# A change to a kernel

A Trainium2 kernel in raw Bass. Each change is traced through the code before it is run; then its result is given, and at the end why.

## The inputs

From the reference program:

~~~python
D_MODEL = 1024
BATCH = 1
SEQ = 2048
DEPTH = 1
ATTN_HEADS = 8
ATTN_KV_HEADS = 2
ATTN_HEAD_DIM = 64
ATTN_GROUP = ATTN_HEADS // ATTN_KV_HEADS
WINDOW = 128
ATTN_BLOCK = 128
ROT_DIM = ATTN_HEAD_DIM // 4
ROPE_THETA = 500000.0
ATTN_Q_WIDTH = ATTN_HEADS * ATTN_HEAD_DIM
ATTN_KV_WIDTH = ATTN_KV_HEADS * ATTN_HEAD_DIM
DN_HEADS = 4
DN_KEY_DIM = 128
DN_VAL_DIM = 128
DN_CONV = 4
DN_CHUNK = 64
DN_K_WIDTH = DN_HEADS * DN_KEY_DIM
DN_V_WIDTH = DN_HEADS * DN_VAL_DIM
DN_CONV_DIM = 2 * DN_K_WIDTH + DN_V_WIDTH
MIX_WIDTH = ATTN_Q_WIDTH + DN_V_WIDTH
FFN_HIDDEN = ((-(-8 * D_MODEL // 3) + 255) // 256) * 256
NORM_EPS = 1e-6
IN_SPLIT_SIZES = (ATTN_Q_WIDTH, ATTN_KV_WIDTH, ATTN_KV_WIDTH, DN_CONV_DIM,
                  DN_HEADS, DN_HEADS, DN_V_WIDTH, D_MODEL, D_MODEL)
IN_WIDTH = sum(IN_SPLIT_SIZES)
kernel_name = "hybrid_swa_sink_gdn_swiglu_adaln"
F32 = jnp.float32
_drawn_inputs = setup_inputs
def setup_inputs(seed: int = 0) -> dict:
    key = jax.random.key(seed)
    ks = jax.random.split(key, 24)
    D = D_MODEL
    def nrm(k, shape, fan_in):
        return jax.random.normal(k, shape, F32) * (fan_in ** -0.5)
    def gain(k, shape):
        return 1.0 + 0.02 * jax.random.normal(k, shape, F32)
    x = jax.random.normal(ks[0], (BATCH, SEQ, D), F32)
    c = jax.random.normal(ks[1], (BATCH, D), F32)
    offset = jax.random.randint(ks[2], (BATCH, 1), 0, 4096, dtype=jnp.int32)
    positions = offset + jnp.arange(SEQ, dtype=jnp.int32)[None, :]
    dt = jnp.exp(jax.random.uniform(ks[13], (DEPTH, DN_HEADS), F32,
                                    jnp.log(0.001), jnp.log(0.1)))
    return {
        "x": x,
        "c": c,
        "positions": positions,
        "ada_w": nrm(ks[3], (DEPTH, D, 6 * D), D),
        "ada_b": 0.01 * jax.random.normal(ks[4], (DEPTH, 6 * D), F32),
        "norm1_g": gain(ks[5], (DEPTH, D)),
        "w_in": nrm(ks[6], (DEPTH, D, IN_WIDTH), D),
        "conv_w": nrm(ks[7], (DEPTH, DN_CONV, 1, DN_CONV_DIM), DN_CONV),
        "q_norm_g": gain(ks[8], (DEPTH, ATTN_HEAD_DIM)),
        "k_norm_g": gain(ks[9], (DEPTH, ATTN_HEAD_DIM)),
        "sinks": 0.5 * jax.random.normal(ks[10], (DEPTH, ATTN_HEADS), F32),
        "a_log": jnp.log(jax.random.uniform(ks[11], (DEPTH, DN_HEADS), F32, 1.0, 16.0)),
        "dt_bias": dt + jnp.log(-jnp.expm1(-dt)),
        "dn_norm_g": gain(ks[12], (DEPTH, DN_VAL_DIM)),
        "w_branch": nrm(ks[14], (DEPTH, MIX_WIDTH, D), ATTN_Q_WIDTH),
        "w_out": nrm(ks[15], (DEPTH, D, D), D),
        "norm2_g": gain(ks[16], (DEPTH, D)),
        "w_gate_up": nrm(ks[17], (DEPTH, D, 2 * FFN_HIDDEN), D),
        "w_down": nrm(ks[18], (DEPTH, FFN_HIDDEN, D), FFN_HIDDEN),
    }
def setup_inputs(seed=0):
    import zlib
    import numpy as np
    out = dict(_drawn_inputs(seed))
    spreads = {}
    factors = {'ada_b': 3.852,
     'norm1_g': 6.297,
     'q_norm_g': 36.043,
     'k_norm_g': 33.046,
     'sinks': 200.0,
     'dn_norm_g': 22.564,
     'norm2_g': 15.323}
    for name, (base, spread) in spreads.items():
        noise = np.random.default_rng([zlib.crc32(name.encode()), seed]).standard_normal(out[name].shape)
        drawn = base * np.exp(spread * noise) if base else spread * noise
        out[name] = __import__('jax').numpy.asarray(drawn.astype(out[name].dtype))
    for name, factor in factors.items():
        out[name] = (out[name] * factor).astype(out[name].dtype)
    return out
~~~

## The kernel

This version passes the check below. Parts that the changes do not touch are left out, as marked.

~~~python
import concourse.bass as bass
from concourse import mybir
import numpy as np
P = 128
D = 1024
SEQ = 2048
HEADS, KV_HEADS, HEAD_DIM = 8, 2, 64
GROUP = HEADS // KV_HEADS
ROT = HEAD_DIM // 4
THETA = 500000.0
DN_HEADS, DN_DIM, TAPS = 4, 128, 4
FFN = 2816
# ... lines 13 to 19 left out
DNT = 3 * DN_HEADS
# ... lines 21 to 34 left out
U_DN = 0
U_AT = U_DN + DNT
U_Z = U_AT + 2 * (ATW // 256)
U_GATE = U_Z + 4
U_BRANCH = U_GATE + 2 * KD
U_OUT = U_BRANCH + KD
U_PER = U_OUT + 8
RING = 3
assert U_PER % RING == 0
UW = 1024
# ... lines 45 to 52 left out
assert J_PER % 4 == 0
# ... lines 54 to 58 left out
def rank_of(which):
    return which - sum(w < which for w in N_OUT.values())
def adds_of(which):
    return KD - 2 if which in N_OUT.values() else KD - 1
def adds_before(which):
    return sum(adds_of(i) for i in range(which))
# ... lines 65 to 68 left out
J_BOTH = J_BA + 2
def sequence():
    units, banks = [], []
    for b in range(NB):
        units += [(U_DN + c, "third bank" if c == 2 else "bank") for c in range(DNT)]
        banks += ["A"] * (2 + DNT + J_BRANCH - J_AT) + ["V"] * (J_PER - J_BRANCH)
        for i in range(3):
            units += [(U_AT + 2 * i, "half"), (U_AT + 2 * i + 1, "two banks")]
        units += [(U_Z + h, "bank") for h in range(DN_HEADS)]
        units += [(U_GATE + i, "bank") for i in range(2 * KD)] + [(U_BRANCH + i, "two banks") for i in range(KD)]
        units += [(U_OUT + i, "bank") for i in range(8)]
    assert len(units) == NB * U_PER and len(banks) == NB * J_PER
    return units, banks
UNITS, BANKS = sequence()
def emptied(b, j, who):
    return BANKS[:b * J_PER + j].count(who)
def last_uses():
    found, j, halves = [], 0, 0
    for _, kind in UNITS:
        if kind == "half":
            halves += 1
            found.append(("half", halves))
        else:
            j += {"bank": 1, "two banks": 2, "third bank": 3}[kind]
# ... lines 93 to 98 stand in the diff
ADA_SUMS = (4, 5, 6, 7, 8, 9, 10, 11)
ADA_BUFFER = (0, 1, 2, 3, 0, 1, 0, 1, 0, 1, 0, 1)
ADA_LANDED = (16, 16, 16, 16, 48, 48, 80, 80, 112, 112, 144, 144)
ADA_BANK = (2, 3, 2, 3, 2, 2, 2, 2, 2, 2, 2, 2)
ADA_ISSUE = {4: (0,), 6: (1,), 18: (2,), 20: (3,)}
def gate_order():
    order = [(i, p) for p in (1, 2) for i in range(2)] + [(2, 1), (2, 2)]
    order += [(1, 5), (0, 5)] + [(i, p) for p in (6, 3, 7, 4) for i in range(2)]
    for i in range(2, NFT):
        order += [(i, 5)] + ([(i, 2)] if i > 2 else []) + [(i, 6), (i, 3), (i, 7)]
        if i + 1 < NFT:
            order.append((i + 1, 1))
        order.append((i, 4))
    return order
GATE_ORDER = gate_order()
GATE_AT = {step: n for n, step in enumerate(GATE_ORDER)}
N_GATE = len(GATE_ORDER)
DOWN_PRODUCTS = (1, 2, 6, 5, 7, 3, 4)
DOWN_ORDER = [(p, kk) for p in DOWN_PRODUCTS for kk in range(NPAIR)]
N_DOWN_STEPS = len(DOWN_ORDER)
N_STEPS = N_GATE + N_DOWN_STEPS
assert N_GATE == 7 * NFT and N_STEPS == 231
SUMMED = [p in (3, 5, 6, 7) for _, p in GATE_ORDER] + [p in (3, 6, 7) for p, _ in DOWN_ORDER]
N_SUMS = sum(SUMMED)
# ... lines 123 to 125 left out
def sums_upto(n):
    return sum(SUMMED[:n + 1])
# ... lines 128 to 142 left out
class Signal:
    def __init__(self, sem, per, before=0):
        self.sem, self.per, self.before = sem, per, before
    def at(self, b, n):
        return b * self.per + (self.before + n)
def layer_program(nc, x, cond, pos, ada_w, ada_bc, g1, g2, qkg, sinks, a_log, dt_bias, conv_w,
# ... lines 149 to 154 left out
    def at(name, shape, dt, offset):
        t = nc.alloc_sbuf_tensor_at(name, shape, dt, offset=offset)
        return t, offset + -(-int(np.prod(shape[1:])) * size[dt] // 32) * 32
# ... lines 158 to 160 left out
    w_raw = [sb(f"w_raw{s}", [P, UW]) for s in range(RING)]
    w_hi = [sb(f"w_hi{s}", [P, UW], fp32r) for s in range(RING)]
    w_lo = [sb(f"w_lo{s}", [P, UW], fp32r) for s in range(RING)]
# ... lines 164 to 199 left out
    raw_last, o = at("raw_last", [P, UW], fp32, place_z)
# ... lines 201 to 256 left out
    assert o <= zone1 + 3 * WQ
# ... lines 258 to 264 left out
    assert o <= zone5 - 2 * KD * BLK * 4
# ... lines 266 to 270 left out
    assert o <= top[0]
    td_raw = [at(f"td_raw{k}", [P, BLK], fp32, start + 2048 * k)[0] for k in range(6)]
    place_hi = start + RING * UW * 4
    place_lo = place_hi + RING * UW * 4
    fw_both, _ = at("fw_both", [P, 2, RING * UW], fp32r, place_hi)
# ... lines 276 to 310 left out
    nea = sb("nea", [P, DN_HEADS])
    al = sb("al", [P, DN_HEADS])
    snk = sb("snk", [P, HEADS])
    TH = [P, NT, DN_HEADS]
    g_e, g_b, g_nb, g_a, g_y, g_l, g_c, g_r, g_g, g_egc, g_dl, g_ed, g_ngc, g_negc, g_br, g_nbr, g_qe = [
        sb(f"g_{n}", TH) for n in ("e", "b", "nb", "a", "y", "l", "c", "r", "g", "egc", "dl", "ed", "ngc", "negc", "br",
                                   "nbr", "qe")]
    gcs = sb("gcs", [P, 2, NT, DN_HEADS])
    a_ss, a_rs = sb("a_ss", [P, HEADS + KV_HEADS]), sb("a_rs", [P, HEADS + KV_HEADS])
    a_mx, a_sm = sb("a_mx", [P, HEADS]), sb("a_sm", [P, HEADS])
    d_ss, d_rt = sb("d_ss", [P, 2 * DN_HEADS]), sb("d_rt", [P, DN_HEADS])
    d_rk = sb("d_rk", [P, DN_HEADS])
    o_ss, o_rs = sb("o_ss", [P, DN_HEADS]), sb("o_rs", [P, DN_HEADS])
    n_ss, n_rs = sb("n_ss", [P, NT]), sb("n_rs", [P, NT])
    d_bias = sb("d_bias", [P, 4])
    w_sa1 = sb("w_sa1", [P, FW])
    w_sa = (w_sa0, w_sa1)
    NPOS = SEQ // P
    pos_i, o = at("pos_i", [P, NPOS], i32, place_pos)
    pos_f, o = at("pos_f", [P, NPOS], fp32, o)
    ang, o = at("ang", [P, NPOS, ROT // 2], fp32, o)
    turn, o = at("turn", [P, NPOS, ROT // 2], fp32, o)
    ang_r, o = at("ang_r", [P, NPOS, ROT // 2], fp32, o)
    park_nt, park_at, park_kd, park_vr, image_t, image_u = [
# ... lines 335 to 340 stand in the diff
    mb = nc.alloc_psum_tensor("mb", [P, 4 * 512], fp32)
    def slot(b, u):
        return (b * U_PER + u) % RING
    def bank(j):
        return gb[:, (j % 4) * 512:(j % 4) * 512 + 512]
    def pair(j):
        return gb[:, (j % 4) * 512:(j % 4) * 512 + 1024].rearrange("p (t n) -> p t n", t=NT)
    def m(i, heads=4):
        return mb[:, i * 512:i * 512 + heads * P].rearrange("p (h n) -> p h n", h=heads)
    def ada_bank(turn):
        return mb[:, ADA_BANK[turn] * 512:ADA_BANK[turn] * 512 + 512]
    def ada_total(turn):
        return ada_sum[:, turn % 3, :]
    def halves(old):
        return mb[:, 0:1024].rearrange("p (b w n) -> p b w n", b=2, w=4)[:, :, 2 * old:2 * old + 2, :]
    def by_parity(ap):
        return ap.rearrange("p (a b) n -> p b a n", b=2)
    def heads_of(t):
        return slice(t * DN_HEADS, (t + 1) * DN_HEADS)
    def base_blocks(ap, n):
        return ap[n * BASE:(n + 1) * BASE, :, n * BASE:(n + 1) * BASE].rearrange("r q c -> q r c")
    def chain(c):
        return m(2) if c < 2 else m(1)
    def block_of(ap, r, c, n):
# ... lines 365 to 369 left out
    def sig(name, per, before=0):
        return Signal(nc.alloc_semaphore(name), per, before)
    w_loaded = [nc.alloc_semaphore(f"w_loaded{s}") for s in range(RING)]
# ... lines 373 to 380 left out
    def gate_raw(b, v):
        return raw_last if v % 4 == 3 else w_raw[(U_PER * (b + 1) + v % 4) % RING]
    def raw_loads(v):
        return 16 * (v // 4 + 1 + (v % 4 == 1))
    def part_slot(b, n):
        r = n + W_AHEAD
        return 2 * ((U_PER * (b + 1) + r // 2 - 1) % RING) + r % 2
# ... lines 388 to 405 left out
    w_high = sig("w_high", U_PER)
    w_ready = sig("w_ready", U_PER, RING)
# ... lines 408 to 413 left out
    n_added, n_stat, n_ms, n_pow, n_spread = [
        nc.alloc_semaphore(f"n_{s}") for s in ("added", "stat", "ms", "pow", "spread")]
# ... lines 416 to 429 left out
    tok_turned, d_sq, d_ssq, d_root, vr_ready, kd_ready, masked, gram, decays, f_ready, q_decayed = [
        sig(s, NT) for s in ("tok_turned", "d_sq", "d_ssq", "d_root", "vr_ready", "kd_ready", "masked", "gram", "decays",
                             "f_ready", "q_decayed")]
    parked = [sig(f"parked{k}", 128) for k in range(2)]
    gathered, imaged_t, imaged_u, first_t, first_u = [
        sig(s, 16 * NBASE) for s in ("gathered", "imaged_t", "imaged_u", "first_t", "first_u")]
    begun, inverted, transposed = sig("begun", 1), sig("inverted", 1), sig("transposed", 1)
    summed = sig("summed", 2 * NT)
    tri_loaded = [sig(f"tri_loaded{k}", 96) for k in range(2)]
    vr_loaded, ak_loaded = sig("vr_loaded", 64), sig("ak_loaded", 128)
    x_prod, x_ready, y_prod, t_merged, ks_prod, r_ready, x2_prod, x2_ready, up_prod, u_merged = [
        sig(s, NT) for s in ("x_prod", "x_ready", "y_prod", "t_merged", "ks_prod", "r_ready", "x2_prod", "x2_ready",
                             "up_prod", "u_merged")]
    z_prod, v_ready, kv_prod, s_ready = (sig("z_prod", NT), sig("v_ready", NT), sig("kv_prod", NT), sig("s_ready", NT, 1))
    o_sq, o_ssq, o_rstd, o_ready, o_turned, dn_saved = [
        sig(s, NT) for s in ("o_sq", "o_ssq", "o_rstd", "o_ready", "o_turned", "dn_saved")]
    oT_high, oT_ready = sig("oT_high", 2), sig("oT_ready", 2)
    gate_open, mg_full, mg_high, mg_ready = [sig(s, KD) for s in ("gate_open", "mg_full", "mg_high", "mg_ready")]
    p_sum, p_high, p_ready, p_used = (sig("p_sum", N_SUMS), sig("p_high", N_STEPS), sig("p_ready", N_STEPS),
                                      sig("p_used", N_STEPS))
    gate_acts, gate_sums = sig("gate_acts", len(ACT_TASKS)), sig("gate_sums", len(SUM_TASKS))
    spill_ready = sig("spill_ready", NPAIR)
    tk_raw, tp_raw, tk_high, tk_ready = sig("tk_raw", 8), sig("tp_raw", 8), sig("tk_high", 20), sig("tk_ready", 20)
    raw_in = [nc.alloc_semaphore(f"raw_in{k}") for k in range(6)]
# ... lines 454 to 463 stand in the diff
        nc.alloc_semaphore(s) for s in ("consts_in", "cond_in", "pool_set", "pos_in", "picks_set", "picks_summed", "w_ba_in")]
    ada_in = [nc.alloc_semaphore(f"ada_in{k}") for k in range(4)]
    c_silu, ada_rows, ada_kept, ada_done, ada_prod, ada_read, ang_done, sin_done, nea_exp = [
        nc.alloc_semaphore(s) for s in ("c_silu", "ada_rows", "ada_kept", "ada_done", "ada_prod", "ada_read", "ang_done",
                                        "sin_done", "nea_exp")]
    zeroed = nc.alloc_semaphore("zeroed")
    ada_half = [nc.alloc_semaphore(f"ada_half{k}") for k in range(4)]
    x_half = nc.alloc_semaphore("x_half")
    alone = nc.alloc_semaphore("alone")
    N_CONSTS, N_COND = 6, 4
    wq_first = [Signal(ada_half[k], 16, 16) for k in range(3)]
    wq_in = {1: Signal(ada_half[3], 48, 16), 2: Signal(x_half, 48, 16), 3: Signal(pos_in, 48, 16)}
    xd_in = [Signal(ada_in[k], 16, (144, 144, 16, 16)[k]) for k in range(4)]
# ... lines 477 to 484 stand in the diff
        eng.wait_ge(signal.sem, value)
        eng.sem_inc(alone, 1)
    x_t = x.rearrange("b k p n -> b p k n")
    out_t = out.rearrange("b k p n -> b p k n")
    with nc.Block() as block:
        @block.sync
        def _(sp):
            first_half, last_half = slice(0, 4), slice(4, 8)
            def load_piece(turn):
                k = ADA_BUFFER[turn]
                sp.dma_start(ada_buf[k][:, first_half, :], ada_w[ADA_PIECE[turn]][:, first_half, :]
                             ).then_inc(ada_half[turn] if turn < ADA_FIRST else ada_in[k], 16)
                sp.dma_start(ada_buf[k][:, last_half, :], ada_w[ADA_PIECE[turn]][:, last_half, :]).then_inc(ada_in[k], 16)
            def load_unit_at_once(u):
                sp.dma_start(w_raw[u][:, :], wstream[u]).then_inc(w_loaded[u], 16)
            load_piece(0)
            for s in (w_ready, full, half_done, silu_done, stored, s_ready):
                sp.sem_inc(s.sem, s.before)
            sp.dma_start(xs[:, first_half, :], x_t[0, :, first_half, :]).then_inc(x_half, 16)
            sp.dma_start(xs[:, last_half, :], x_t[0, :, last_half, :]).then_inc(x_loaded, 16)
            load_piece(1)
            load_unit_at_once(0)
            load_unit_at_once(1)
            load_piece(2)
            load_piece(3)
# ... lines 510 to 517 stand in the diff
                if former and former[-1] in ADA_ROWS:
                    sp.wait_ge(ada_rows, ADA_ROWS.index(former[-1]) + 1)
                elif former:
                    sp.wait_ge(ada_done, ADA_SUMS.index(former[-1]) + 1)
                if turn in (8, 9):
                    sp.wait_ge(v_evac, emptied(0, J_OUT, "V"))
                load_piece(turn)
            for dst, src in ((gains, qkg), (taps, conv_w), (dng, dn_g)):
                sp.dma_start(dst[:], src).then_inc(consts_in, 16)
            for dst, src in ((snk, sinks), (al, a_log), (dtb, dt_bias)):
                sp.dma_start(dst[:, :], src.to_broadcast([P, src.shape[1]])).then_inc(consts_in, 16)
            def clear_images():
                sp.wait_ge(pool_set, 1)
                for t in range(NT):
                    for image in (image_t, image_u):
                        sp.dma_start(image[:, heads_of(t), :], state[:, :, :]).then_inc(zeroed, 16)
            def park(b, t):
                sp.wait_ge(f_ready.sem, f_ready.at(b, t + 1))
                for kept, staged in ((park_nt, st_nt), (park_at, st_at), (park_kd, st_kd), (park_vr, st_vr)):
                    sp.dma_start(kept[:, heads_of(t), :], staged[t % 2][:, :, :]).then_inc(parked[t % 2].sem, 16)
            def gather(b):
                for k in range(2):
                    sp.wait_ge(parked[k].sem, parked[k].at(b, 128))
                for n in range(NBASE):
                    sp.dma_start(nt_c[n * NC:(n + 1) * NC, :, :], base_blocks(park_nt, n)).then_inc(gathered.sem, 16)
# ... lines 543 to 573 left out
            for b in range(NB):
                for u in range(U_PER):
# ... lines 576 to 600 left out
                    if u == U_OUT + 5:
# ... lines 602 to 616 left out
                        clear_images()
                    if b == 2 and u < RING:
                        sp.wait_ge(t_ready.sem, t_ready.at(0, (73, 75, 77)[u]))
                    if b or u >= RING:
                        load_unit(b, u)
                if b % 2 == 0:
                    continue
                be = b // 2
                def load_raw(v, tile=None):
                    sp.dma_start(gate_raw(b, v)[:, :], wgate[v if tile is None else tile]).then_inc(f_loaded[v % 4].sem, 16)
                def store_hidden(q):
                    sp.wait_ge(spill_ready.sem, spill_ready.at(be, q + 1))
                    sp.dma_start(park_t[be][q], spill[:, 0:7, :]).then_inc(spilled.sem, 16)
                def load_parts(n):
                    k = part_slot(b, n)
                    if n < PARTS:
                        sp.wait_ge(full.sem, full.at(b, J_OUT + (6, 7, 7, 8, 8, 6)[n]))
                    else:
                        sp.wait_ge(p_used.sem, p_used.at(be, n - PARTS + 1))
                    if n == 0:
                        for done in range(PARTS):
                            sp.wait_ge(parts_out[done].sem, parts_out[done].at(0, 16 * len(uses[done])))
                    sp.dma_start(fw_both[:, :, k * FW:k * FW + FW].bitcast(fp32), park_w[n]).then_inc(parts_in[k].sem, 16)
                if be == 0:
# ... lines 641 to 647 stand in the diff
                                sp.wait_ge(p_ready.sem, p_ready.at(be, GATE_AT[i - 2, 4 if v % 2 else 7] + 1))
                            load_raw(v, 4 if v == 1 else v)
                        if i == 1:
                            sp.wait_ge(p_ready.sem, p_ready.at(be, GATE_AT[2, 2] + 1))
                            load_raw(1)
                        if i % 2 and i >= 3:
                            q = i // 2 - 1
                            sp.wait_ge(spill_ready.sem, spill_ready.at(be, q + 1))
                            sp.dma_start(park_t[be][q], spill[:, 0:7, :]).then_inc(spilled.sem, 16)
                if be:
                    for n in range(N_GATE):
                        load_parts(n)
                        for q in range(NPAIR - 1):
                            if n == GATE_AT[2 * q + 1, 4] + 8:
                                store_hidden(q)
                    for k in range(PARTS):
                        sp.wait_ge(parts_in[k].sem, parts_in[k].at(0, 16 * len(uses[k])))
                pieces = (slice(0, 2), slice(2, 6), slice(6, NPAIR))
                def load_down(q, k):
                    sp.dma_start(wq[q][:, pieces[k], :], wdown[q][:, pieces[k], :]).then_inc(
                        wq_in[q].sem if q else wq_first[k].sem, 16)
                def load_hidden(step):
                    p, kk = DOWN_ORDER[step]
                    place = HIDDEN_AT[p]
                    k = raw_slot(step)
                    sp.dma_start(td_raw[k][:, :], park_t[be][kk, :, place, :]).then_inc(t_loaded[k].sem, 16)
# ... lines 674 to 715 left out
        def _(pool):
# ... lines 717 to 746 left out
            for b in range(NB):
# ... lines 748 to 776 left out
                def first_sums(b):
                    be = b // 2
                    if be == 0:
                        for v in (0, 2):
                            pool.wait_ge(f_loaded[v].sem, f_loaded[v].at(be, 16))
# ... lines 782 to 807 left out
                for c in (2, 3):
                    out_power(c)
                norm_power(N_NEXT[b])
                if b % 2:
                    norm_power(N_OUT[b])
                    first_sums(b)
                if b == 1:
                    norm_power(N_DOWN)
        @block.scalar
        def _(act):
            act.dma_start(cs[:], cond).then_inc(cond_in, 16)
            act.dma_start(cbias[:], ada_bc).then_inc(cond_in, 16)
            act.dma_start(nrm_g[:, 0, :], g1).then_inc(cond_in, 16)
            act.dma_start(nrm_g[:, 1, :], g2).then_inc(cond_in, 16)
            act.dma_start(pos_i[:, :], pos).then_inc(pos_in, 16)
            act.wait_ge(cond_in, 16 * N_COND)
            act.activation(cs[:, :], cs[:, :], ACT.Silu).then_inc(c_silu, 1)
            def unit_used(b, u):
                g = b * U_PER + u
                if g >= 0:
                    which, n = LAST_USE[g]
                    signal = full if which == "full" else half_done
                    act.wait_ge(signal.sem, signal.at(0, n))
            def split(b, u):
# ... lines 832 to 842 stand in the diff
                if which == N_OPEN and k > 4:
                    act.wait_ge(n_added, k - 4)
                if which and k > 2:
                    act.wait_ge(n_added, adds_before(which) + k - 2)
                act.activation(square_of(which, k), x_tile, ACT.Square).then_inc(n_sq.sem, 1)
            def norm_high(which, k):
                mod, source = (1, xs[:, k, :]) if which in (2, 6) else (0, nf[:, k % 2, :])
                act.wait_ge(n_scaled.sem, n_scaled.at(which, k + 1))
                act.activation(h_hi[:, k, :], source, ACT.Identity, bias=mod_b[:, mod, k:k + 1]).then_inc(n_high.sem, 1)
            def park_tiles(b, c):
                part = slice(2 * c, 2 * c + 2)
                act.wait_ge(x1_out.sem, x1_out.at(b, 2 * c + 2))
                act.dma_start(park_x[b][:, part, :], x1[:, part, :]).then_inc(stored.sem, 16)
            def high(b, n):
                be, r = b // 2, n + W_AHEAD
                if be and n < N_GATE:
                    return
                if not be and PARTS <= n < N_GATE + PARTS:
                    done = parts_out[part_slot(b, n - PARTS)]
                    act.wait_ge(done.sem, done.at(0, parts_count(n - PARTS)))
                if n < PARTS:
                    act.wait_ge(full.sem, full.at(b, J_OUT + (6, 7, 7, 8, 8, 6)[n]))
                else:
                    act.wait_ge(p_used.sem, p_used.at(be, n - PARTS + 1))
                if n < N_GATE:
                    i, p = GATE_ORDER[n]
                    if (i, p) == (2, 1):
                        act.wait_ge(f_loaded[1].sem, f_loaded[1].at(be, 16))
                    elif p in (1, 4):
                        v = 2 * i + (p == 4)
                        act.wait_ge(f_loaded[v % 4].sem, f_loaded[v % 4].at(be, raw_loads(v)))
# ... lines 874 to 887 left out
            def token_high(b, step):
                be, k = b // 2, raw_slot(step)
                act.wait_ge(t_loaded[k].sem, t_loaded[k].at(be, 16 * (step // 6 + 1)))
# ... lines 891 to 934 left out
            act.wait_ge(picks_summed, 1)
            act.activation(rows_of[:, :, :], of_tile[0:GCK, 0, :].unsqueeze(2).to_broadcast([GCK, NT, P]), ACT.Copy
                           ).then_inc(picks_set, 1)
            def keep_rows(turn):
                act.wait_ge(ada_rows, ADA_ROWS.index(turn) + 1)
                if turn == 3:
                    act.wait_ge(ada_prod, 1)
                act.activation(ada_total(turn), ada_bank(turn), ACT.Copy).then_inc(ada_kept, 1)
# ... lines 943 to 949 left out
            act.activation(sinb[:, :, :], ang_r[:, :, :], ACT.Sin).then_inc(sin_done, 1)
            act.activation(cosb[:, :, :], ang[:, :, :], ACT.Sin).then_inc(sin_done, 1)
# ... lines 952 to 964 left out
            def constants():
                act.wait_ge(consts_in, 16 * N_CONSTS)
                act.activation(nea[:, :], al[:, :], ACT.Exp).then_inc(nea_exp, 1)
# ... lines 968 to 970 left out
            for b in range(NB):
# ... lines 972 to 1038 left out
                split(b, U_AT + 2)
                features(0)
                split(b, U_AT + 3)
                token_out(0)
                split(b, U_AT + 4)
                key_decays(0)
                features(1)
                split(b, U_AT + 5)
# ... lines 1047 to 1193 left out
                split(b, U_OUT + 2)
                for i in range(8):
# ... lines 1196 to 1200 left out
                    if i < 5 or (b % 2 == 0 and i < 7):
                        split(b, U_OUT + i + 3)
# ... lines 1203 to 1275 left out
        def _(dve):
# ... lines 1277 to 1281 left out
            MAGIC = float(1.5 * 2 ** 23)
            def modulation(turn):
                v, half = divmod(ADA_PIECE[turn], 2)
                dve.wait_ge(ada_prod, turn + 1)
                dst = (mod_b, mod_a, mod_g)[v % 3][:, v // 3, half * 4:half * 4 + 4]
                dve.tensor_tensor(dst, ada_bank(turn)[:, 0:4], cbias[:, v, half * 4:half * 4 + 4], ALU.add).then_inc(ada_read, 1)
                if v % 3 == 1:
                    dve.drain()
                    dve.tensor_scalar(dst, dst, 1.0, None, ALU.add)
                    dve.drain()
                    dve.tensor_tensor(dst, dst, nrm_g[:, v // 3, half * 4:half * 4 + 4], ALU.mult)
                    dve.drain()
            def ada_sums(turn):
                buf, total = ada_buf[ADA_BUFFER[turn]], ada_total(turn)
                dve.wait_ge(ada_in[ADA_BUFFER[turn]], ADA_LANDED[turn])
                dve.wait_ge(ada_prod, turn)
                for k in range(KD):
                    if k == 0:
                        last = dve.tensor_scalar(total, buf[:, k, :], cs[:, 0:1], None, ALU.mult)
                    else:
                        dve.drain()
                        last = dve.scalar_tensor_tensor(total, buf[:, k, :], cs[:, k:k + 1], total, ALU.mult, ALU.add)
                last.then_inc(ada_done, 1)
            def split(b, u):
# ... lines 1306 to 1312 stand in the diff
                dve.wait_ge(n_sq.sem, n_sq.at(which, k + 1))
                dve.drain()
                total = square_of(which, 0)
                dve.tensor_tensor(total, total, square_of(which, k), ALU.add).then_inc(n_added, 1)
            def norm_mean(which):
                dve.wait_ge(n_stat, which + 1)
                dve.tensor_scalar(n_ss[:, :], mb[:, 0:NT], 1.0 / D, EPS, ALU.mult, ALU.add).then_inc(n_ms, 1)
            def norm_scale(which, k, x_tile):
                mod = 1 if which in (2, 3, 6, 7) else 0
                scaled = x_tile if mod else nf[:, k % 2, :]
                if k == 0:
                    dve.wait_ge(n_spread, which + 1)
                dve.drain()
                dve.scalar_tensor_tensor(scaled, root_of(which), mod_a[:, mod, k:k + 1], x_tile,
                                         ALU.mult, ALU.mult).then_inc(n_scaled.sem, 1)
            def norm_low(which, k):
                mod, source = (1, xs[:, k, :]) if which in (2, 6) else (0, nf[:, k % 2, :])
                dve.wait_ge(n_high.sem, n_high.at(rank_of(which), k + 1))
                dve.scalar_tensor_tensor(h_lo[:, k, :], source, mod_b[:, mod, k:k + 1], h_hi[:, k, :].bitcast(fp32),
                                         ALU.add, ALU.subtract).then_inc(n_ready.sem, 1)
            dve.wait_ge(pool_set, 1)
            dve.memset(g_wide[:, :], 0.0)
            dve.tensor_reduce(gather8[:, :], ident[:, :].rearrange("p (q c) -> p c q", c=32)[:, 0:2 * DN_HEADS, :], AX.X, ALU.add)
            dve.tensor_reduce(of_head[:, :], ident[:, :].rearrange("p (q h) -> p h q", h=DN_HEADS), AX.X, ALU.add)
# ... lines 1337 to 1339 left out
            dve.tensor_tensor(of_tile[:, 0, :], of_tile[:, 0, :], of_tile[:, 1, :], ALU.add).then_inc(picks_summed, 1)
            dve.wait_ge(cond_in, 16 * N_COND)
            dve.wait_ge(c_silu, 1)
# ... lines 1343 to 1397 left out
            def scales():
                dve.wait_ge(consts_in, 16 * N_CONSTS)
                dve.wait_ge(nea_exp, 1)
                dve.tensor_scalar(nea[:, :], nea[:, :], -1.0, None, ALU.mult)
                dve.tensor_scalar(gains[:, 0, :], gains[:, 0, :], HEAD_DIM ** -0.5, None, ALU.mult)
                dve.wait_ge(sin_done, 2)
# ... lines 1404 to 1411 left out
            def weight_sum(b, n):
# ... lines 1413 to 1419 left out
                if n < N_GATE:
                    i, p = GATE_ORDER[n]
                    gate, up = gate_raw(b, 2 * i), gate_raw(b, 2 * i + 1)
                    if p == 5:
                        v = 2 * i + 1
                        dve.wait_ge(f_loaded[v % 4].sem, f_loaded[v % 4].at(be, raw_loads(v)))
                        last = dve.tensor_tensor(out, up[:, 0:FW], up[:, FW:], ALU.add)
                    elif p == 6:
                        if i == 2:
                            dve.wait_ge(f_loaded[0].sem, f_loaded[0].at(be, raw_loads(4)))
# ... lines 1430 to 1554 left out
            for b in range(NB):
# ... lines 1556 to 1662 left out
                split(b, U_AT + 2)
# ... lines 1664 to 1668 left out
                for t in range(NT):
                    split(b, U_AT + 2 * t + 3)
                    split(b, U_AT + 2 * t + 4)
# ... lines 1672 to 1862 left out
                split(b, U_OUT + 2)
                dve.wait_ge(x1_loaded.sem, x1_loaded.at(b, 16))
                for i in range(KD):
# ... lines 1866 to 1876 left out
                    if i < 5 or (b % 2 == 0 and i < 7):
                        split(b, U_OUT + i + 3)
# ... lines 1879 to 1975 left out
        def _(pe):
            pe.wait_ge(pool_set, 1)
            def ada_product(turn):
                if turn in ADA_ROWS:
                    pe.wait_ge(ada_kept, ADA_ROWS.index(turn) + 1)
# ... lines 1981 to 1990 left out
            def ada_row_sums(turn, some=range(KD)):
# ... lines 1992 to 2001 left out
                if KD - 1 in some:
                    last.then_inc(ada_rows, 1)
# ... lines 2004 to 2017 left out
            def keep_warm(j, count):
                for _ in range(count):
                    pe.matmul(bank(j)[:, 0:P], ident[:, :], ident[:, :], start=True, stop=True)
            def norm_spread(which):
                pe.wait_ge(n_pow, which + 1)
                for t in range(NT):
                    last = pe.matmul(root_of(which)[:, t * P:t * P + P], n_rs[:, t:t + 1].to_broadcast([P, P]), ident[:, :],
                                     start=True, stop=True)
                last.then_inc(n_spread, 1)
            keep_warm(3, 14)
            pe.wait_ge(c_silu, 1)
            ada_row_sums(0)
            keep_warm(3, 4)
            ada_product(0)
            keep_warm(3, 21)
            ada_row_sums(1, range(4))
            norm_stat(N_OPEN)
            ada_row_sums(1, range(4, KD))
            norm_spread(N_OPEN)
            ada_product(1)
            keep_warm(3, 8)
            def free_bank(b, j):
                g = b * J_PER + j - 4
                if b == 2 and j < 4:
# ... lines 2042 to 2052 stand in the diff
                    w = (w_lo if part == 2 else w_hi)[s][:, k * P:k * P + P]
                    r = (lo if part == 1 else hi)[:, k, :]
                    last = pe.matmul(bank(j), w, r, start=(i == 0), stop=(i == n - 1))
                return last
            def by_group(b, j, hi, lo):
                pe.wait_ge(w_ba_in, 16)
                free_bank(b, j)
                for part in (hi, lo):
                    for k in range(KD):
                        rows = slice(32 * (k % GROUPS), 32 * (k % GROUPS) + 32)
                        last = pe.matmul(bank(j)[rows, :], w_ba[:, k, :], part[:, k, :].bitcast(fp32),
                                         start=(part is hi and k < GROUPS), stop=(part is lo and k >= GROUPS))
# ... lines 2065 to 2071 stand in the diff
                for t in range(NT):
                    if t == 2 and between is not None:
                        between()
                    for k in range(kn):
                        for part in range(3):
                            l = (lo if part == 1 else hi)[:, half * kn + k, t * P:t * P + P]
                            w = (w_lo if part == 2 else w_hi)[s][:, k * 256:k * 256 + 256]
                            first = half == 0 and k == 0 and part == 0 and t % 2 == 0
                            final = half == 1 and k == kn - 1 and part == 2
                            last = pe.matmul(pair(j)[:, t, :], l, w, start=first, stop=final, skip_group_check=True)
                return last
            def turn_qk(b, t):
                pe.wait_ge(qk_ready.sem, qk_ready.at(b, t + 1))
                for h in range(4):
                    pe.transpose(m(0)[:, h, :], qk[:, h * P:h * P + P], ident[:, :])
                pe.transpose(m(1)[:, 0, :], qk[:, HEADS * HEAD_DIM:QKW], ident[:, :]).then_inc(qk_turned.sem, 1)
            def product(out, k, tile, hi, lo, c, first, last):
                for part in range(3):
                    w = (fw_lo if part == 2 else fw_hi)[k][:, c * P:c * P + P]
                    done = pe.matmul(out, w, (lo if part == 1 else hi)[:, tile, :] if tile is not None else (lo if part == 1 else hi),
                                     start=(first and part == 0), stop=(last and part == 2), skip_group_check=True)
                return done
            def gate_bank_free(b, i, p):
                be = b // 2
                if p == 1 and i < 2:
# ... lines 2097 to 2109 left out
            def gate_product(b, n, k):
                i, p = GATE_ORDER[n]
                if k == 0:
                    if b // 2:
                        landed = parts_in[part_slot(b, n)]
# ... lines 2115 to 2130 left out
            for b in range(NB):
# ... lines 2132 to 2185 left out
                def turn_features(t):
                    if t == 0:
                        pe.wait_ge(silu_done.sem, silu_done.at(b, 8))
                        pe.wait_ge(g_all.sem, g_all.at(b, 1))
                        pe.wait_ge(picks_set, 1)
# ... lines 2191 to 2217 left out
                token_half(U_AT, J_AT, 0)
                for t in range(NT):
                    u, j = U_AT + 2 * t, J_AT + 2 * t
# ... lines 2221 to 2381 left out
                fill(7)
                level_x2(2)
                fill(6)
                level_u(2)
                turn_delta(1)
                fill(5)
                level_x(3)
                solve(2)
                fill(4)
                level_y(3)
                fill(6)
                delta_products(2)
                level_x2(3)
                fill(7)
                level_u(3)
                fill(5)
                keys_state(3)
                fill(8)
                solve(3)
                turn_delta(2)
                fill(12)
                delta_products(3)
                fill(16 * 24)
                turn_delta(3)
# ... lines 2406 to 2412 stand in the diff
                    s = slot(b, u)
                    for k in range(4):
                        for part in range(3):
                            kk = 4 * side + k
                            w = (w_lo if part == 2 else w_hi)[s][:, kk * P:kk * P + P]
                            side_hi, side_lo = ((oA_hi, oA_lo), (oD_hi, oD_lo))[side]
                            r = (side_lo if part == 1 else side_hi)[:, k, :]
                            last = pe.matmul(bank(j), w, r, start=(k == 0 and part == 0), stop=(k == 3 and part == 2))
                    if side:
                        last.then_inc(full.sem, 2)
                branch(0, 0)
                branch(1, 0)
                branch(0, 1)
                branch(1, 1)
                for i in range(2, KD):
                    branch(i, 0)
                    branch(i, 1)
                def merged_ready(k):
                    pe.wait_ge(mg_ready.sem, mg_ready.at(b, k + 1))
                feature_pair(U_OUT, J_OUT, mg_hi, mg_lo, range(KD), merged_ready)
                norm_stat(N_NEXT[b])
                for i in range(2, KD):
                    if i == 3:
                        norm_spread(N_NEXT[b])
                    feature_unit(U_OUT + i, J_OUT + i, mg_hi, mg_lo)
# ... lines 2438 to 2490 left out
def kernel(x, c, positions, ada_w, ada_b, norm1_g, w_in, conv_w, q_norm_g, k_norm_g, sinks, a_log, dt_bias,
# ... lines 2492 to 2500 left out
    def feature(w, n0):
        return w[:, n0:n0 + P].reshape(KD, P, P).transpose(1, 0, 2).reshape(P, UW)
# ... lines 2503 to 2511 left out
    assert len(units) == U_PER
# ... lines 2513 to 2536 left out
    for name, a in ins.items():
        a = arr(a)
        arrays[f"in_{name}"] = a
        args.append(nc.dram_tensor(f"in_{name}", a.shape, mybir.dt.from_np(a.dtype), kind="ExternalInput").ap())
    args.append(nc.dram_tensor("out_0", (NB, KD, P, BLK), mybir.dt.float32, kind="ExternalOutput").ap())
# ... lines 2542 to 2544 left out
~~~

## The check

Each version is built for the chip and then run in the instruction-level simulator with its race detector on. The run must end, and the outputs must be finite and agree with the reference within bounds. A version can fail by a data race, a semaphore race, a deadlock, NaN or inf, wrong values, a read of memory that it has not written, or a refusal by the build. The simulator fills memory that was never written with NaN and refuses most reads of bytes that still belong to an earlier tile.

## Change 1, to the kernel above

~~~diff
--- before.py
+++ after.py
@@ -93,6 +93,12 @@
             found.append(("full", j))
     return found, halves // NB
 LAST_USE, HALVES = last_uses()
+def is_kept(g):
+    return g >= U_PER and g % U_PER >= U_AT
+def splits_to(g):
+    return sum(not is_kept(i) for i in range(g + 1))
+KEPT_PER_SLOT = (U_PER - U_AT) // RING
+assert U_AT % RING == 0
 ADA_FIRST, ADA_TURNS = 4, 12
 ADA_PIECE = (2, 0, 3, 1) + tuple(range(4, 12))
 ADA_ROWS = (0, 1, 2, 3)
@@ -335,6 +341,7 @@
         nc.dram_tensor(f"scratch_{n}", (P, NC, P), fp32, kind="Internal").ap()
         for n in ("nt", "at", "kd", "vr", "t", "u")]
     park_x = [nc.dram_tensor(f"scratch_x{b}", (P, KD, BLK), fp32, kind="Internal").ap() for b in range(NB)]
+    park_u = nc.dram_tensor("scratch_units", (U_PER - U_AT, P, UW), fp32, kind="Internal").ap()
     park_w = nc.dram_tensor("scratch_parts", (N_GATE, P, 2, FW), fp32, kind="Internal").ap()
     park_t = [nc.dram_tensor(f"scratch_hid{k}", (NPAIR, P, 7, BLK), fp32, kind="Internal").ap() for k in range(NB // 2)]
     gb = nc.alloc_psum_tensor("gb", [P, 4 * 512], fp32)
@@ -454,10 +461,17 @@
     slots = [sum(raw_slot(step) == k for step in range(N_DOWN_STEPS)) for k in range(6)]
     gate_loads = [16 * (2 * NFT // 4 + (k == 1)) if k < 4 else 0 for k in range(6)]
     uses = [[n for n in range(N_GATE) if part_slot(1, n) == k] for k in range(PARTS)]
-    per_raw = [16 * (slots[k] + len(uses[k])) for k in range(6)]
-    f_loaded = [Signal(raw_in[k], per_raw[k]) for k in range(4)]
-    t_loaded = [Signal(raw_in[k], per_raw[k], gate_loads[k]) for k in range(6)]
-    parts_in = [Signal(raw_in[k], 0, gate_loads[k] + 16 * slots[k]) for k in range(6)]
+    unit_in = [KEPT_PER_SLOT * 16 if k >= 4 else 0 for k in range(6)]
+    per_raw = [16 * (slots[k] + len(uses[k])) + 2 * unit_in[k] for k in range(6)]
+    f_loaded = [Signal(raw_in[k], per_raw[k], unit_in[k]) for k in range(4)]
+    t_loaded = [Signal(raw_in[k], per_raw[k], unit_in[k] + gate_loads[k]) for k in range(6)]
+    parts_in = [Signal(raw_in[k], 0, 3 * unit_in[k] + gate_loads[k] + 16 * slots[k]) for k in range(6)]
+    def kept_landed(b, u):
+        k = (5, 4, None)[slot(b, u)]
+        n = (b - 1) * KEPT_PER_SLOT * 16 + 16 * ((u - U_AT) // RING + 1)
+        if k is None:
+            return sin_done, 1 + n
+        return raw_in[k], n + (gate_loads[k] + 16 * slots[k] if b >= 2 else 0)
     t_high, t_ready = sig("t_high", N_DOWN_STEPS), sig("t_ready", N_DOWN_STEPS)
     d_evac, d_last = sig("d_evac", 28), sig("d_last", 3)
     consts_in, cond_in, pool_set, pos_in, picks_set, picks_summed, w_ba_in = [
@@ -477,8 +491,12 @@
     out_stored = [Signal(w_ba_in, 32, 16), Signal(cond_in, 32, 16 * N_COND), Signal(consts_in, 32, 16 * N_CONSTS),
                   sig("out_last", 32)]
     spilled = Signal(zeroed, 16 * NPAIR, 16 * 2 * NT)
+    unit_out = [Signal(sem, 0, 1) for sem in (c_silu, picks_set, picks_summed)]
     parts_out = [Signal(sem, 0, before) for sem, before in (
-        (c_silu, 1), (ada_kept, len(ADA_ROWS)), (nea_exp, 1), (picks_set, 1), (picks_summed, 1), (ada_rows, len(ADA_ROWS)))]
+        (c_silu, 1 + KEPT_PER_SLOT * 16), (ada_kept, len(ADA_ROWS)), (nea_exp, 1), (picks_set, 1 + KEPT_PER_SLOT * 16),
+        (picks_summed, 1 + KEPT_PER_SLOT * 16), (ada_rows, len(ADA_ROWS)))]
+    def store_landed(u):
+        return unit_out[u % RING].sem, unit_out[u % RING].at(0, 16 * ((u - U_AT) // RING + 1))
     def parts_count(n):
         return 16 * (uses[part_slot(1, n)].index(n) + 1)
     def wait_alone(eng, signal, value):
@@ -510,8 +528,11 @@
             load_unit_at_once(2)
             sp.dma_start(w_ba[:, :, :], w_ba_cols).then_inc(w_ba_in, 16)
             def load_unit(b, u):
-                sp.wait_ge(w_ready.sem, b * U_PER + (u + 1))
-                s = slot(b, u)
+                g, s = b * U_PER + u, slot(b, u)
+                if is_kept(g - RING):
+                    sp.wait_ge(w_high.sem, w_high.at(0, g - RING + 1))
+                else:
+                    sp.wait_ge(w_ready.sem, w_ready.at(0, splits_to(g - RING)))
                 sp.dma_start(w_raw[s][:, :], wstream[UNITS[b * U_PER + u][0]]).then_inc(w_loaded[s], 16)
             def load_later(turn):
                 former = [t for t in range(turn) if ADA_BUFFER[t] == ADA_BUFFER[turn]]
@@ -641,7 +662,7 @@
                     for i in range(NFT):
                         for v in (2 * i, 2 * i + 1):
                             if v < 3:
-                                sp.wait_ge(w_ready.sem, w_ready.at(b, U_OUT + 6 + v))
+                                sp.wait_ge(w_high.sem, w_high.at(b, U_OUT + 6 + v))
                             elif v == 3:
                                 sp.wait_ge(dn_saved.sem, dn_saved.at(b, NT))
                             else:
@@ -832,11 +853,22 @@
                 s = slot(b, u)
                 if b * U_PER + u >= NB * U_PER:
                     return
+                unit_used(b, u - RING)
+                if is_kept(b * U_PER + u):
+                    if b == 1 and u == U_AT:
+                        for last in range(U_PER - RING, U_PER):
+                            act.wait_ge(*store_landed(last))
+                    act.dma_start(w_lo[s][:, :].bitcast(fp32), park_u[u - U_AT]).then_inc(kept_landed(b, u)[0], 16)
                 act.wait_ge(w_loaded[s], 16 * ((b * U_PER + u) // RING + 1))
-                unit_used(b, u - RING)
                 if b == 2 and u < RING:
                     act.wait_ge(p_used.sem, p_used.at(0, (229, 231, 227)[u]))
                 act.activation(w_hi[s][:, :], w_raw[s][:, :], ACT.Copy).then_inc(w_high.sem, 1)
+                if U_AT + 2 <= b * U_PER + u < U_PER + 2:
+                    store_unit(b * U_PER + u - 2)
+            def store_unit(g):
+                s = g % RING
+                act.wait_ge(w_ready.sem, w_ready.at(0, splits_to(g)))
+                act.dma_start(park_u[g - U_AT], w_lo[s][:, :].bitcast(fp32)).then_inc(unit_out[s].sem, 16)
             def norm_squares(which, k, x_tile):
                 if k == 0 and which:
                     act.wait_ge(n_stat, which)
@@ -1306,7 +1338,12 @@
                 s = slot(b, u)
                 if b * U_PER + u >= NB * U_PER:
                     return
-                dve.wait_ge(w_high.sem, b * U_PER + (u + 1))
+                g = b * U_PER + u
+                if is_kept(g):
+                    return
+                dve.wait_ge(w_high.sem, w_high.at(0, g + 1))
+                if U_AT <= g - RING < U_PER:
+                    dve.wait_ge(*store_landed(g - RING))
                 dve.tensor_tensor(w_lo[s][:, :], w_raw[s][:, :], w_hi[s][:, :].bitcast(fp32), ALU.subtract
                                   ).then_inc(w_ready.sem, 1)
             def norm_add(which, k):
@@ -2042,11 +2079,18 @@
                     pe.wait_ge(d_evac.sem, d_evac.at(0, 25 + j))
                 elif g >= 0:
                     pe.wait_ge(a_evac if BANKS[g] == "A" else v_evac, emptied(0, g + 1, BANKS[g]))
+            def parts_there(b, u):
+                g = b * U_PER + u
+                if is_kept(g):
+                    pe.wait_ge(w_high.sem, w_high.at(0, g + 1))
+                    pe.wait_ge(*kept_landed(b, u))
+                else:
+                    pe.wait_ge(w_ready.sem, w_ready.at(0, splits_to(g)))
             def by_feature(b, u, j, hi, lo, kk=range(KD), first=0, count=None):
                 s, n = slot(b, u), 3 * len(kk)
                 count = n if count is None else count
                 if first == 0:
-                    pe.wait_ge(w_ready.sem, w_ready.at(b, u + 1))
+                    parts_there(b, u)
                     free_bank(b, j)
                 for i in range(first, first + count):
                     k, part = kk[i // 3], i % 3
@@ -2065,7 +2109,7 @@
                 return last
             def by_token(b, u, j, half, hi, lo, kn=4, between=None):
                 s = slot(b, u)
-                pe.wait_ge(w_ready.sem, w_ready.at(b, u + 1))
+                parts_there(b, u)
                 if half == 0:
                     free_bank(b, j)
                     free_bank(b, j + 1)
@@ -2406,7 +2450,7 @@
                 def branch(i, side):
                     u, j = U_BRANCH + i, J_BRANCH + 2 * i + side
                     if side == 0:
-                        pe.wait_ge(w_ready.sem, w_ready.at(b, u + 1))
+                        parts_there(b, u)
                     if i == 0:
                         pe.wait_ge(oT_ready.sem, oT_ready.at(b, side + 1))
                     free_bank(b, j)
~~~

### Trace

1. Hunks, in order.
   - Helpers: `is_kept`, `splits_to`, `KEPT_PER_SLOT`.
   - DRAM: `park_u`, one tile per unit from `U_AT` on.
   - Counts of `raw_in[4]` and `raw_in[5]` are shifted. `kept_landed` puts the new loads on `raw_in[5]`, `raw_in[4]` and `sin_done`.
   - `unit_out` uses `c_silu`, `picks_set`, `picks_summed`; the `parts_out` bases move.
   - `load_unit` waits on `w_high` or on a compressed `w_ready`.
   - The raw gate loads wait on `w_high`.
   - Scalar `split`: loads `w_lo` from `park_u` for kept units, stores `w_lo` in block 0, and moves `unit_used` up.
   - Vector `split`: returns for kept units and waits for stores.
   - TensorE: `parts_there` replaces three waits.

2. Constants. Three unit pairs give U_AT=12, U_Z=18, U_GATE=22, U_BRANCH=38, U_OUT=46, U_PER=54. Both 54 and 12 divide by 3, and `KEPT_PER_SLOT` is 42/3 = 14, or 224 counts per slot and block. `slot(b,u)` is u%3. Kept units are g = 66..107, 120..161, 174..215.

3. Does `w_ready` still count right? SP adds 3 first, and `w_ready.at(0,n)` is n+3. The old wait for g was g+1 = (g-2)+3, meaning unit g-3 was split. The new one is `splits_to(g-3)`+3. For g=3 it is 4. For g=66, `splits_to(63)`=64 gives 67, as before. For g=69 the former unit 66 is kept, so SP waits `w_high` ≥ 67. Only ScalarE reads `w_raw` there, so that suffices. For g=120, `splits_to(117)` = 66+10 = 76. The DVE increments are one per non-kept unit, which agrees.

4. Raw gate loads: `w_high.at(b, U_OUT + 6 + v)` with b=1 gives units 51, 52, 53 for v=0, 1, 2, and `gate_raw(1,v)` is `w_raw[v]`. The last reader of each slot has finished. Closed.

5. Stores in block 0. `store_unit` runs for g=14..55 and stores units 12..53. It waits `w_ready.at(0, splits_to(g))`, so the DVE subtraction is complete. The next writer of that `w_lo` slot is `split` of g+3: `if U_AT <= g - RING < U_PER: dve.wait_ge(*store_landed(g - RING))`. For g=15 this is c_silu ≥ 1+16. For g=54 it is 1+224. For g=56 it is picks_summed ≥ 225, from unit 53, stored in the call for g=55. Consecutive stores of one slot therefore never overlap, so their semaphores are not shared by two DMAs in flight.

6. Do the borrowed semaphores disturb old waits? `c_silu`, `picks_set` and `picks_summed` each stand at 1 before the first store; a store needs a later `w_ready`, which needs a later ScalarE `w_high`. Old waits are for 1. `parts_out` entries 0, 3, 4 gain 224, exactly the 14 stores. Closed.

7. Can the added waits lock? ScalarE at g waits for DVE's split of g-2. DVE at g waits for the store of g-3, issued in ScalarE's call for g-1, before ScalarE's g. The chain goes strictly down in g. In the token phase ScalarE issues split 14, features(0), split 15, token_out(0), split 16. DVE issues 14, then the first part of the work of t=0, then 15 and 16, so it has the split of 13 or 14 behind it. In the output loop ScalarE asks for 47 while splitting 49, and DVE split 48 before the loop. The orders at lines 1047-1193 and 1672-1862 are left out.

8. Kept loads. `unit_used(b, u - RING)` precedes the DMA, so TensorE's last read of that `w_lo` slot is over; that unit's own writer had finished before TensorE read it. At b=1, u=12, ScalarE also waits `store_landed` of 51, 52, 53, each 225, so all 42 tiles of `park_u` are in DRAM. Unit u of each block has the same `UNITS` number, so the low part is the same. The operand is a fp32 view of a [128,1024] fp32r tile, the form already loaded for `fw_both`, and the shape matches `park_u[u - U_AT]`.

9. `raw_in[4]` and `raw_in[5]`. Block 1 adds 224, the down phase 16*slots, blocks 2 and 3 add 448, then come 16*uses and 16*slots. `t_loaded.at(0,n)` = 224+n. `kept_landed(2,12)` = 224+16+16*slots. `parts_in` = 672+16*slots. `t_loaded.at(1,n)` = 16*(slots+uses)+448+224+n. All agree; k<4 is unchanged.

10. Can parts loads meet a kept wait on the same semaphore at b=3? The bounds (6,7,7,8,8,6) pair with part slots 1,2,3,4,5,0 if the ring halves are matched to units 51, 52, 53. Slots 4 and 5 then wait for eight full output banks, after TensorE has passed the waits for 51 and 52. `W_AHEAD` is left out, so this pairing is inferred. The hidden loads' full waits at lines 674 on are also left out.

11. `sin_done`. Two ScalarE activations add 1 each, and DVE waits for 2. `kept_landed` returns `sin_done, 1 + n`. The first slot-2 kept unit, 14 of block 1, therefore waits for 17, while full landing is 18. Is that short wait dangerous? The Trainium skill's DMA page says the 16 increments are posted per engine as data lands, and only the full count means landed. On the chip 2+15 = 17 could let TensorE read `w_lo[2]` one engine's share early. The base is one too low for every slot-2 kept unit.

12. What does the check see? If a DMA's 16 is applied at completion in one step, `sin_done` goes 2 to 18, and 17 is met only by that DMA. The next is 33 against 18 before and 34 after. No other increment can meet it: the next slot-2 load is issued after `unit_used`, which needs TensorE's use of the former. If the sixteen are modelled apart, the result is a race on `w_lo[2]`. The printed lines do not decide which.

13. TensorE `parts_there`: for kept units it waits both `w_high.at(0,g+1)` and the load; for others `splits_to(g)`. `by_feature`, `by_token` and `branch` all use it. DVE's first `split` after kept units, g=108 into `w_lo[0]`, waits `w_high` 109, behind ScalarE's `p_used` wait. Closed.

14. Weighing. Counts, slots, DRAM order and store order agree. The riskiest access is TensorE's read of `w_lo[2]` behind `return sin_done, 1 + n`, one short of full landing. It closes only where a DMA raises its semaphore in one step of 16. If the check splits that step, a race is what is met first. The forecast is a narrow pass, since in whole-DMA steps each such wait is met by the intended load alone.

Verdict before the run: it passes the check (chance of passing: 60 in 100).

### Result

The version failed with a semaphore race.

~~~text
SemaphoreRace: PE (I-16251) waits for semaphore $246 sin_done >= 17, which can be met part-way through Activation (I-2962) (incremented it to 18): on hardware the wait may pass before all of it has landed.
~~~

## Trying a fix

Step 11 of the trace found this fault. The refused wait, sin_done >= 17, is `return sin_done, 1 + n` with n = 16, one short of the message's 18. The base must be 2, for the two Sin activations. The bases of `unit_out` and `parts_out` match their earlier increments.

~~~diff
--- before.py
+++ after.py
@@ -471,5 +471,5 @@
         n = (b - 1) * KEPT_PER_SLOT * 16 + 16 * ((u - U_AT) // RING + 1)
         if k is None:
-            return sin_done, 1 + n
+            return sin_done, 2 + n
         return raw_in[k], n + (gate_loads[k] + 16 * slots[k] if b >= 2 else 0)
     t_high, t_ready = sig("t_high", N_DOWN_STEPS), sig("t_ready", N_DOWN_STEPS)
~~~

Every slot-2 wait becomes 2 + n: 18 for the first, 226 at the end of block 1 and 674 at the end of block 3. Each equals the total after its own load, so none is met part-way or left short. The risk is a second fault that this one hid, likely in the left-out hidden loads or in the shared counts of `raw_in[4]` and `raw_in[5]`. The recounted totals agree there, so a pass is more likely. Chance of passing: 80 in 100.

The patched version passed the check.

The run confirms that `return sin_done, 2 + n` closes the race and that no second fault stood behind it in this check, the left-out hidden loads included; the patched version was not run on a chip. The patch cures the fault: each slot-2 wait now asks for the full landing of its load. It gives up no part of the change, and the printed code shows no other base to mend.

## Why change 1 failed

The deciding rule is in the Trainium skill's DMA page: a DMA's 16 increments come from engines that finish independently, and only the full count means that all data landed. Before the change `w_lo` of a stream unit was written by the Vector engine alone, with one increment of `w_ready`, and `sin_done` took only two single increments, so no wait on either could be met part-way. By that page a chip would be exposed too: TensorE could multiply with stale bytes in part of `w_lo[2]`. Whether it does in a given run depends on timing.

The trace in hindsight. Step 11 found the fault with the right numbers. Step 12 then asked whether whole steps of 16 might hide it and said "The printed lines do not decide which". The stated check fails a semaphore race, and the DMA page cited in step 11 already makes a wait below the full count unsafe, so a pass should not have rested on how the simulator applies the increments. Step 14 carried this into the forecast of a narrow pass.

Step 12's alternative, a race on `w_lo[2]`, was close, but the checker named the short wait itself. The patched version passed with only the base changed, which agrees with the sums of `raw_in[4]` and `raw_in[5]` in step 9 and the store order in step 5.

To carry over. When completions of SP or ScalarE DMAs are put on a semaphore that already served another purpose, add up every earlier increment to get the base, and let each wait for a load ask for that base plus the full increment (16 here) of every DMA it counts. A wait that some of a DMA's 16 increments can meet before the rest have come is a semaphore race.
